# A change to a kernel

A Trainium2 kernel in raw Bass. Each change is traced through the code before it is run; then its result is given, and at the end why.

## The inputs

From the reference program:

~~~python
D_MODEL = 1024
BATCH = 1
SEQ = 256
DEPTH = 2
CHUNK = 64
POOL_WIDTH = D_MODEL // 2
POOL_WINDOWS = (2, 4, 8, 16)
N_POOL_GROUPS = len(POOL_WINDOWS)
POOL_GROUP = POOL_WIDTH // N_POOL_GROUPS
SB_WIDTH = D_MODEL - POOL_WIDTH
SB_HEAD_DIM = 64
SB_HEADS = SB_WIDTH // SB_HEAD_DIM
Q_BLOCK = 128
IN_WIDTH = POOL_WIDTH + 3 * SB_WIDTH
D_FF = 2816
N_EXPERTS = 8
TOP_K = 2
EXPERT_FF = 2816
MOE_BLOCK = 256
N_DENSE = (DEPTH + 1) // 2
N_MOE = DEPTH // 2
DN_ALPHA = (2 * DEPTH) ** 0.25
DN_BETA = (8 * DEPTH) ** -0.25
LN_EPS = 1e-5
HG_HEADS = 4
HG_KDIM = 128
HG_VDIM = 128
HG_CHUNK = 64
ATT_GROUPS = ((128, 1), (512, 4), (2048, 16))
N_GROUPS = 3
ATT_HEADS = 4
ATT_DIM = 128
ROPE_THETA = 500000.0
ROPE_DIM = ATT_DIM // 4
D_FF_2 = 4 * D_MODEL
EPS = 1e-6
HG_QK_W = HG_HEADS * HG_KDIM
HG_V_W = HG_HEADS * HG_VDIM
ATT_W = ATT_HEADS * ATT_DIM
ATT_QKV_W = 3 * N_GROUPS * ATT_W
SPLITS = (HG_QK_W, HG_QK_W, HG_V_W, HG_V_W, ATT_QKV_W, D_MODEL, D_MODEL)
def setup_inputs(seed=0):
    out = dict(first_inputs(seed))
    for name, value in second_inputs(seed + 1).items():
        if name != "x":
            out[name + "_2"] = value
    return out
def setup_inputs(seed=0):
    import zlib
    import numpy as np
    out = dict(_drawn_inputs(seed))
    spreads = {}
    factors = {'norm1_g_2': 5.761, 'hg_lower_bounds_2': 3.783, 'hg_norm_g_2': 7.642}
    for name, (base, spread) in spreads.items():
        noise = np.random.default_rng([zlib.crc32(name.encode()), seed]).standard_normal(out[name].shape)
        drawn = base * np.exp(spread * noise) if base else spread * noise
        out[name] = __import__('jax').numpy.asarray(drawn.astype(out[name].dtype))
    for name, factor in factors.items():
        out[name] = (out[name] * factor).astype(out[name].dtype)
    return out
~~~

## The kernel

This version passes the check below. Parts that the changes do not touch are left out, as marked.

~~~python
from contextlib import ExitStack, contextmanager
import numpy as np
import concourse.bass as bass
from concourse import mybir
F32 = mybir.dt.float32
F32R = mybir.dt.float32r
I8 = mybir.dt.int8
I32 = mybir.dt.int32
ALU = mybir.AluOpType
ACT = mybir.ActivationFunctionType
AX = mybir.AxisListType.X
P = 128
D = 1024
S = 256
TT = S // P
KT = D // P
# ... lines 17 to 48 left out
N_MIXER = 2 * len(MIXER_COLS) + KT
N_FFN = 2 * FT + FT
N_EXPERT = 2 * FT + FT
N_LAYER = 2 * len(LAYER_COLS) + 8 + KT + NT2 + NT2
# ... lines 53 to 82 left out
    half = ROPE_DIM // 2
# ... lines 84 to 95 left out
def tile2(ap):
    return ap.rearrange("p (t n) -> p t n", t=2)
# ... lines 98 to 103 left out
        self.sem, self.n = sem, 0
# ... lines 105 to 107 left out
class Sides:
# ... lines 109 to 112 left out
    def at(self, piece):
        for side in list(self.running):
            if side[0] <= piece and next(side[1], "end") == "end":
# ... lines 116 to 124 left out
def column_loads(w, order):
    return [Load(KT, 256, [(0, 256, w[:, :, n * 256:(n + 1) * 256])]) for n in order]
# ... lines 127 to 137 left out
def mixer_loads(A, layer):
    w = A["w_in"][layer].rearrange("(k p) n -> p k n", p=P)
    return column_loads(w, [c for _, _, c in MIXER_COLS]) + row_loads(A["w_out"][layer], KT)
def all_loads(A):
# ... lines 142 to 148 left out
    for layer in range(DEPTH):
# ... lines 150 to 153 left out
        loads += row_loads(A["w_out_2"][layer], KT)
# ... lines 155 to 162 left out
class Stream:
    def __init__(self, k, name, take, loads, raw, pairs):
# ... lines 165 to 169 left out
        self.cast, self.used = k.sem(name + "cast"), k.sem(name + "used")
# ... lines 171 to 180 left out
class Chip:
    def __init__(self, nc, A, const_at, ctx):
# ... lines 183 to 185 left out
        self.x = [self.sb(n, KT * S, F32R).rearrange("p (k s) -> p k s", k=KT) for n in ("x_high", "x_low")]
# ... lines 187 to 195 left out
        self.banks = [ctx.enter_context(nc.psum_tensor(f"bank{i}", [P, 512], F32))[:, :] for i in range(8)]
# ... lines 197 to 199 left out
        self.used = self.weights.used
# ... lines 201 to 205 left out
    def sem(self, name):
        if name not in self.sems:
            self.sems[name] = self.ctx.enter_context(self.nc.semaphore(name))
        return self.sems[name]
    def shared_const(self, name):
        at, n = self.const_at["shared"][name]
        return self.shared[:, at:at + n]
    def second(self, name):
        at, n = self.const_at["second"][name]
        return self.second_const[:, at:at + n]
    def vec(self, name, layer, n):
        at = self.const_at["vecs"][name] + layer * n
        return self.vecs[:, at:at + n]
    def first_consts(self, const):
        def fc(name):
            at, n = self.const_at["first"][name]
            return const[:, at:at + n]
        self.neg_ge, self.neg_ones, self.before = fc("neg_ge"), fc("neg_ones"), fc("before")
        self.before_bias, self.upto, self.iota = fc("before_bias"), fc("upto"), fc("iota")
        self.inv_count = fc("inv_count").rearrange("p (g s) -> p g s", g=4)
    @contextmanager
    def area(self, name):
        with ExitStack() as stack:
            def take(what, n, a=None, b=None, dt=F32):
                v = stack.enter_context(self.nc.sbuf_tensor(f"{name}_{what}", [P, n], dt))[:, :]
                if b is not None:
                    return v.rearrange("p (a b c) -> p a b c", a=a, b=b)
                return v if a is None else v.rearrange("p (a b) -> p a b", a=a)
            yield take
def sync_weights(k, st, upto):
    q = k.nc.sync
    while st.next_load <= min(upto, st.pieces - 1) // 2:
        i = st.next_load
        before = i - len(st.raw)
        if before >= 0:
            q.wait_ge(st.low_made, 2 * before + 2)
        load = st.loads[i]
        raw = st.raw[i % len(st.raw)].rearrange("p (a b) -> p a b", a=load.rows)
        for lo, hi, src in load.parts:
            q.dma_start(raw[:, :, lo:hi], src).then_inc(st.landed[i % len(st.raw)], 16)
        st.next_load += 1
def scalar_casts(k, st, upto):
    q = k.nc.scalar
    while st.next_cast <= min(upto, st.pieces - 1):
        n = st.next_cast
        raw, high, _ = st.views(n)
        if n % 2 == 0:
            q.wait_ge(st.landed[n // 2 % len(st.raw)], st.landed_count(n // 2))
        if n >= len(st.high):
            q.wait_ge(st.used, n - len(st.high) + 1)
        q.copy(high, raw).then_inc(st.cast, 1)
        st.next_cast += 1
def vector_lows(k, st, upto):
    q = k.nc.vector
    while st.next_low <= min(upto, st.pieces - 1):
        n = st.next_low
        raw, high, low = st.views(n)
        q.wait_ge(st.cast, n + 1)
        q.tensor_tensor(low, raw, high.bitcast(F32), ALU.subtract).then_inc(st.low_made, 1)
        st.next_low += 1
def tensor_piece(k, st):
    n = st.next_piece
    st.next_piece += 1
    k.nc.tensor.wait_ge(st.low_made, n + 1)
    return st.views(n)[1:]
def three(T, out, stationary, moving, start, stop):
# ... lines 272 to 277 stand in the diff
        for kk in range(KT // 2):
            i = half * (KT // 2) + kk
            mine = [v[:, i, j * P:(j + 1) * P] if rows else v[:, i, :] for v in x]
            w = [v[:, kk, :] if rows else v[:, kk, j * P:(j + 1) * P] for v in piece]
            mm = three(k.nc.tensor, out[:, j, :], mine if rows else w, w if rows else mine,
                       start=(i == 0 and j == 0), stop=(i == KT - 1))
    return mm
def row_product(k, piece, x, i, t, tiles, first_bank):
    for half in range(2):
        mm = three(k.nc.tensor, k.banks[first_bank + 2 * t + half], [v[:, i, t * P:(t + 1) * P] for v in x],
                   [v[:, 0, half * 512:(half + 1) * 512] for v in piece], start=(i == 0), stop=(i == tiles - 1))
    return mm
def tensor_tail(k, x, tiles, first_bank, ready):
    T = k.nc.tensor
    pieces = []
    for i in range(tiles - TAIL, tiles):
        pieces.append((i, tensor_piece(k, k.weights)))
        T.wait_ge(*ready(i))
    for i, piece in pieces:
        mm = row_product(k, piece, x, i, 0, tiles, first_bank)
    mm.then_inc(k.sem("half_done"), 1)
    for i, piece in pieces:
        row_product(k, piece, x, i, 1, tiles, first_bank).then_inc(k.used, 1)
def tensor_transposes(k, src, ready):
    T = k.nc.tensor
    ident = k.shared_const("ident")
    for t in range(TT):
        T.wait_ge(*ready[t])
        for g in range(2):
            for i in range(4):
                mm = T.transpose(k.banks[2 * t + g][:, i * P:(i + 1) * P],
                                 src[:, t, (4 * g + i) * P:(4 * g + i + 1) * P], ident)
            mm.then_inc(k.sem("turned"), 1)
def scalar_transposes(k):
    q = k.nc.scalar
    base = 4 * k.transposed
    for b in range(4):
        t, g = divmod(b, 2)
        q.wait_ge(k.sem("turned"), base + b + 1)
        q.copy(k.x[0][:, 4 * g:4 * g + 4, t * P:(t + 1) * P],
               k.banks[b].rearrange("p (k s) -> p k s", k=4)).then_inc(k.sem("x_high_made"), 1)
def vector_transposes(k):
    q = k.nc.vector
    base = 4 * k.transposed
    for b in range(4):
        t, g = divmod(b, 2)
        at = (slice(None), slice(4 * g, 4 * g + 4), slice(t * P, (t + 1) * P))
        q.wait_ge(k.sem("x_high_made"), base + b + 1)
        q.tensor_tensor(k.x[1][at], k.banks[b].rearrange("p (k s) -> p k s", k=4), k.x[0][at].bitcast(F32),
                        ALU.subtract).then_inc(k.sem("x_made"), 1)
def x_ready(k, half):
    return k.sem("x_made"), 4 * k.transposed + 3 + half
def scalar_root(k, src, dst):
    q = k.nc.scalar
    k.roots += 1
    q.wait_ge(k.sem("variance"), k.roots)
    q.activation(dst, src, ACT.Sqrt).then_inc(k.sem("root"), 1)
def scalar_root_ahead(k):
    k.nc.scalar.activation(k.stats[:, 56:57], k.shared_const("ones")[:, 0:1], ACT.Sqrt)
def vector_root(k, v, r):
    V, own = k.nc.vector, k.own_dve
    k.inverted += 1
# ... lines 340 to 376 left out
    for half in range(2):
# ... lines 378 to 382 left out
def vector_residual_norm(k, first_bank, end, gains_ready):
# ... lines 384 to 386 left out
    vector_residual(k, first_bank, 1, (k.used, end))
# ... lines 388 to 399 left out
class MixerArea:
    def __init__(self, take):
        self.uT, self.qT, self.kT = (take(n, 4 * S, 4) for n in ("u", "q", "k"))
        self.v = take("v", TT * 512, TT)
        self.mix = [take(n, KT * S, KT, dt=F32R) for n in ("mix_high", "mix_low")]
# ... lines 405 to 413 left out
def tensor_stick(k, m, layer, w):
    T, done = k.nc.tensor, k.sem("projected")
    z0, z1 = (4, 5) if w == 0 else (6, 7)
    for pair in (w, w + 2):
# ... lines 418 to 421 left out
        for e in range(2):
# ... lines 423 to 426 left out
            mm = T.matmul(z[:, 256:384], k_[:, P:S], q_[:, P:S], start=False, stop=True, skip_group_check=True)
# ... lines 428 to 433 left out
        for e in range(2):
            z = k.banks[(z0, z1)[e]]
            T.matmul(z[:, 0:256], k.neg_ge, sp[:, e, 0:256], start=False, stop=True, skip_group_check=True)
            T.matmul(z[:, P:256], k.neg_ones, sp[:, e, 256:384], start=False, stop=True, skip_group_check=True)
            mm = T.matmul(z[:, 256:384], k.neg_ge, sp[:, e, 256:384], start=False, stop=True, skip_group_check=True)
# ... lines 439 to 445 left out
        for e in range(2):
# ... lines 447 to 449 left out
            mm = T.matmul(y[:, P:S], m.v[:, 1, head * SB_DIM:(head + 1) * SB_DIM], att[:, e, 256:384],
                          start=False, stop=True, skip_group_check=True)
# ... lines 452 to 523 left out
        own.up()
        G.tensor_tensor(dst[:, g:4, lag:S], src[:, g:4, lag:S], src[:, g:4, 0:S - lag], ALU.add).then_inc(own.sem, 1)
        G.wait_ge(own.sem, own.up())
        src = dst
    for g in range(4):
        s_ = m.pooled(g)
        G.tensor_tensor(s_, s_, k.inv_count[:, g, :], ALU.mult).then_inc(own.sem, 1)
        G.wait_ge(own.sem, own.up())
        G.tensor_tensor(s_, s_, m.uT[:, g, :], ALU.subtract).then_inc(k.sem("pooled"), 1)
def tensor_pool(k, m, layer):
    T = k.nc.tensor
    for _ in range(3):
        yield
    T.wait_ge(k.sem("loaded_pool_w"), 16 * (layer + 1))
    for g in range(4):
        T.wait_ge(k.sem("pooled"), 4 * layer + g + 1)
        if g:
            T.wait_ge(k.sem("pool_scaled"), 4 * layer + g)
        T.matmul(k.banks[3][:, 0:256], m.pool_w[:, g, :], m.pooled(g), start=True, stop=True).then_inc(
            k.sem("pool_mapped"), 1)
        yield
        yield
def scalar_pool(k, m, layer):
    A_ = k.nc.scalar
    for _ in range(3):
        yield
    for g in range(4):
        yield
        A_.wait_ge(k.sem("pool_mapped"), 4 * layer + g + 1)
        A_.activation(m.pooled(g), k.banks[3][:, 0:256], ACT.Copy,
                      scale=k.vec("pool_scale", layer, 4)[:, g:g + 1]).then_inc(k.sem("pool_scaled"), 1)
        A_.wait_ge(k.sem("pool_scaled"), 4 * layer + g + 1)
        A_.copy(m.mix[0][:, g, :], m.pooled(g)).then_inc(k.sem("pool_high"), 1)
        yield
def vector_pool(k, m, layer):
    V = k.nc.vector
    for _ in range(3):
        yield
    for g in range(4):
        yield
        V.wait_ge(k.sem("pool_high"), 4 * layer + g + 1)
        V.tensor_tensor(m.mix[1][:, g, :], m.pooled(g), m.mix[0][:, g, :].bitcast(F32), ALU.subtract).then_inc(
            k.sem("pool_low"), 1)
        yield
def mix_ready(k, layer, i):
    if i < 4:
        return k.sem("pool_low"), 4 * layer + i + 1
    pair = i - 4
    return k.sem(f"stick_low{pair % 2}"), 2 * layer + pair // 2 + 1
def mixer_sides(pool, sticks):
    sides = Sides()
    sides.add(4, pool)
    for stick in sticks:
        sides.add(8, stick)
    return sides
def tensor_mixer(k, m, layer):
    T = k.nc.tensor
    sides = mixer_sides(tensor_pool(k, m, layer), [tensor_stick(k, m, layer, w) for w in range(2)])
    T.wait_ge(k.sem("loaded_shared"), 16)
    T.wait_ge(k.sem("loaded_consts"), 32)
    tensor_transposes(k, k.h, [norm_ready(k, t) for t in range(TT)])
# ... lines 585 to 595 stand in the diff
        T.wait_ge(*mix_ready(k, layer, i))
        if i == 0:
            T.wait_ge(k.sem("projected"), 8 * layer + 8)
            T.wait_ge(k.sem("pool_scaled"), 4 * layer + 4)
        for t in range(TT):
            mm = row_product(k, piece, m.mix, i, t, KT, 0)
        mm.then_inc(k.used, 1)
        sides.at(16 + i)
    sides.finish()
    tensor_tail(k, m.mix, KT, 0, lambda i: mix_ready(k, layer, i))
def scalar_mixer(k, m, layer):
    A_, base = k.nc.scalar, AT_MIXER[layer]
    sides = mixer_sides(scalar_pool(k, m, layer), [scalar_stick(k, m, layer, w) for w in range(2)])
    A_.dma_start(m.pool_w, k.A["pool_w"][layer].rearrange("g c d -> c g d")).then_inc(
        k.sem("loaded_pool_w"), 16)
    scalar_gains(k, k.A["ln1_g"][layer:layer + 1, :], k.A["ln1_b"][layer:layer + 1, :])
    scalar_transposes(k)
    if layer == 1:
        A_.wait_ge(k.sem("levels_made"), 1)
    for c, (name, j, _) in enumerate(MIXER_COLS):
        for half in range(2):
            i = 2 * c + half
            scalar_casts(k, k.weights, base + i + PAIRS - 1)
            sides.at(i)
        A_.wait_ge(k.used, base + 2 * c + 2)
        src = tile2(k.banks[c % 3])
        if name == "v":
            A_.copy(m.v[:, :, j * 256:(j + 1) * 256], src).then_inc(k.sem("projected"), 1)
        else:
            dst = {"u": m.uT, "q": m.qT, "k": m.kT}[name][:, 2 * j:2 * j + 2, :]
            A_.activation(dst, src, ACT.Copy, scale=0.125 if name == "q" else 1.0).then_inc(k.sem("projected"), 1)
        if layer == 1 and c == 1:
            scalar_lower_bounds(k)
    for i in range(16, 16 + KT - TAIL):
        scalar_casts(k, k.weights, base + i + PAIRS - 1)
        sides.at(i)
    scalar_casts(k, k.weights, base + N_MIXER)
    sides.finish()
    scalar_residual_norm(k, base + N_MIXER)
def vector_mixer(k, m, layer):
    base = AT_MIXER[layer]
    sides = mixer_sides(vector_pool(k, m, layer), [vector_stick(k, m, layer, w) for w in range(2)])
    vector_transposes(k)
    for i in range(16 + KT - TAIL):
        vector_lows(k, k.weights, base + i + PAIRS - 1)
        sides.at(i)
        if layer == 1 and i == 3:
            vector_lower_bounds(k)
    vector_lows(k, k.weights, base + N_MIXER)
    sides.finish()
    vector_residual_norm(k, 0, base + N_MIXER, (k.sem("loaded_gains"), 32 * (2 * layer + 1)))
def gpsimd_mixer(k, m, layer):
    gpsimd_pool(k, m, layer)
def bound_columns(k):
    at = k.const_at["vecs"]["hg_lb"]
    return k.vecs[:, at:at + 4], k.vecs[:, at + 4:at + 8], k.lbs[:, 16:20], k.lbs[:, 20:24], k.lbs[:, 24:28]
def vector_lower_bounds(k):
    V, own = k.nc.vector, k.own_dve
    lb0, lb1, x_, n_, l_ = bound_columns(k)
    V.tensor_tensor(x_, lb1, lb0, ALU.subtract).then_inc(k.sem("bounds_apart"), 1)
    V.memset(k.lbs[:, 0:4], -1.0e30)
    V.memset(k.lbs[:, 8:12], 0.0)
    V.wait_ge(k.sem("bounds_apart"), 1)
    V.wait_ge(k.sem("bounds_soft"), 1)
    V.scalar_tensor_tensor(out=k.lbs[:, 4:8], in0=x_, scalar=0.0, in1=l_, op0=ALU.min, op1=ALU.subtract).then_inc(
        own.sem, 1)
    V.wait_ge(own.sem, own.up())
    V.tensor_tensor(k.lbs[:, 12:16], k.lbs[:, 4:8], x_, ALU.subtract).then_inc(own.sem, 1)
    V.wait_ge(own.sem, own.up())
def scalar_lower_bounds(k):
    A_, own = k.nc.scalar, k.own_act
    lb0, lb1, x_, n_, l_ = bound_columns(k)
    A_.wait_ge(k.sem("bounds_apart"), 1)
    A_.activation(n_, x_, ACT.Abs).then_inc(own.sem, 1)
    A_.wait_ge(own.sem, own.up())
    A_.activation(l_, n_, ACT.Exp, scale=-1.0).then_inc(own.sem, 1)
    A_.wait_ge(own.sem, own.up())
    A_.activation(l_, l_, ACT.Ln, bias=1.0).then_inc(k.sem("bounds_soft"), 1)
class FfnArea:
    def __init__(self, take):
        self.levels_in = take("levels_in", (len(HG_LEVELS) + 1) * P)
        self.hid = [take(n, FT * S, FT, dt=F32R) for n in ("hid_high", "hid_low")]
        self.gate = [take(f"gate{i}", 512, 2) for i in range(2)]
def tensor_ffn(k, m):
    T = k.nc.tensor
    tensor_transposes(k, k.h, [norm_ready(k, t) for t in range(TT)])
    for j in range(FT // 2):
# ... lines 683 to 693 stand in the diff
        for t in range(TT):
            mm = row_product(k, piece, m.hid, i, t, FT, 4)
        mm.then_inc(k.used, 1)
    tensor_tail(k, m.hid, FT, 4, lambda i: (k.sem("hid_low"), i // 2 + 1))
def scalar_ffn(k, m):
    A_, base = k.nc.scalar, AT_FFN
    A_.wait_ge(*norm_ready(k, 1))
    A_.dma_start(k.second_const, k.A["const_second"]).then_inc(k.sem("loaded_second"), 16)
    A_.dma_start(m.levels_in, k.A["const_levels"]).then_inc(k.sem("loaded_levels"), 16)
    scalar_gains(k, k.A["ln2_g"][0:1, :], k.A["ln2_b"][0:1, :])
    scalar_transposes(k)
    for j in range(FT // 2):
        at = base + 4 * j
        scalar_casts(k, k.weights, at + PAIRS - 1)
        scalar_casts(k, k.weights, at + PAIRS)
        A_.wait_ge(k.used, at + 2)
        if j >= 2:
            A_.wait_ge(k.sem("hid_low"), j - 1)
        A_.activation(m.gate[j % 2], tile2(k.banks[2 * (j % 2)]), ACT.Silu).then_inc(k.sem("gate_out"), 1)
        scalar_casts(k, k.weights, at + PAIRS + 1)
        scalar_casts(k, k.weights, at + PAIRS + 2)
        A_.wait_ge(k.sem("gated"), j + 1)
        A_.copy(m.hid[0][:, 2 * j:2 * j + 2, :], m.gate[j % 2]).then_inc(k.sem("hid_high"), 1)
    for i in range(FT - TAIL):
        scalar_casts(k, k.weights, base + 2 * FT + i + PAIRS - 1)
    scalar_casts(k, k.weights, base + N_FFN)
    scalar_residual_norm(k, base + N_FFN)
def vector_ffn(k, m):
    V, base = k.nc.vector, AT_FFN
    vector_transposes(k)
    for j in range(FT // 2):
        at = base + 4 * j
        vector_lows(k, k.weights, at + PAIRS + 2)
        V.wait_ge(k.used, at + 4)
        V.wait_ge(k.sem("gate_out"), j + 1)
        V.tensor_tensor(m.gate[j % 2], tile2(k.banks[2 * (j % 2) + 1]), m.gate[j % 2], ALU.mult).then_inc(
            k.sem("gated"), 1)
        V.wait_ge(k.sem("hid_high"), j + 1)
        V.tensor_tensor(m.hid[1][:, 2 * j:2 * j + 2, :], m.gate[j % 2], m.hid[0][:, 2 * j:2 * j + 2, :].bitcast(F32),
                        ALU.subtract).then_inc(k.sem("hid_low"), 1)
    for i in range(FT - TAIL):
        vector_lows(k, k.weights, base + 2 * FT + i + PAIRS - 1)
    vector_lows(k, k.weights, base + N_FFN)
    vector_residual_norm(k, 4, base + N_FFN, (k.sem("loaded_gains"), 32 * 2))
def gpsimd_ffn(k, m):
    G = k.nc.gpsimd
    G.wait_ge(k.sem("loaded_levels"), 16)
    G.tensor_copy(k.hg_levels.rearrange("p l s -> p (l s)"), m.levels_in).then_inc(k.sem("levels_made"), 1)
class MoeArea:
    def __init__(self, take):
        self.router = take("router", KT * E, KT)
        self.router_split = take("router_split", KT * 2 * E, KT, dt=F32R)
        self.logits_T = take("logits_T", S)
        self.r = {n: take(n, TT * E, TT) for n in ("logits", "first", "rest", "second", "t0", "t1")}
        self.r.update({n: take(n, TT * (E + 1), TT) for n in ("sel", "gate")})
        self.mx = take("mx", 8)
        self.base = take("base", 2 * TT * (E + 1), 2, TT)
        self.pick, self.pickg = take("pick", TT * P, TT), take("pickg", TT * P, TT)
        self.pickT = [take(f"pickT{i}", TT * P, TT) for i in range(2)]
        self.xs = [[take(f"xs_{n}{i}", KT * SLOTS, KT, dt=F32R) for n in ("high", "low")] for i in range(2)]
        self.y = [take(f"y{i}", D) for i in range(2)]
        self.hidT = [take(n, FT * SLOTS, FT, dt=F32R) for n in ("hidT_high", "hidT_low")]
        self.gate_s, self.hid_s = [take(f"gate_s{i}", 256) for i in range(2)], [take(f"hid_s{i}", 256) for i in range(2)]
        self.total = take("total", TT * D, TT)
def tensor_route(k, m):
    T = k.nc.tensor
    ident, ones = k.shared_const("ident"), k.shared_const("ones")
    tensor_transposes(k, k.h, [norm_ready(k, t) for t in range(TT)])
    T.wait_ge(*x_ready(k, 1))
    T.wait_ge(k.sem("router_low"), 1)
    for i in range(KT):
        for v in k.x:
            mm = T.matmul(k.banks[4][0:2 * E, 0:S], m.router_split[:, i, :], v[:, i, :],
                          start=(i == 0 and v is k.x[0]), stop=(i == KT - 1 and v is k.x[1]))
# ... lines 768 to 770 left out
        mm = T.transpose(k.banks[5][:, t * 2 * E:(t + 1) * 2 * E], m.logits_T[0:2 * E, t * P:(t + 1) * P],
                         ident[0:2 * E, 0:2 * E])
    mm.then_inc(k.sem("logits_turned"), 1)
    T.wait_ge(k.sem("routed"), 1)
    bank, sel = k.banks[5], m.r["sel"]
    T.matmul(bank[:, 0:E], k.upto, sel[:, 0, 0:E], start=True, stop=True)
    T.matmul(bank[:, E:2 * E], k.upto, sel[:, 1, 0:E], start=True, stop=False)
    T.matmul(bank[:, E:2 * E], ones, sel[:, 0, 0:E], start=False, stop=True)
    T.matmul(bank[:, 2 * E:3 * E], ones, sel[:, 0, 0:E], start=True, stop=False)
    T.matmul(bank[:, 2 * E:3 * E], ones, sel[:, 1, 0:E], start=False, stop=True).then_inc(k.sem("ranked"), 1)
# ... lines 781 to 886 left out
def tensor_gather(k, m, u):
    T, n = k.nc.tensor, u.n
    yield
    T.wait_ge(k.sem("picked"), 2 * n + 2)
    for g in range(2):
# ... lines 892 to 899 left out
        for i in range(4):
            for t in range(TT):
                kk = 4 * g + i
                mm = T.matmul(k.banks[6 + g][:, i * P:(i + 1) * P], k.h[:, t, kk * P:(kk + 1) * P], m.pick[:, t, :],
# ... lines 904 to 910 left out
        mm = T.transpose(k.banks[6][:, t * P:(t + 1) * P], m.pickg[:, t, :], k.shared_const("ident"))
# ... lines 912 to 914 left out
def scalar_gather(k, m, u):
# ... lines 916 to 925 left out
    A_.copy(u.pickT, tile2(k.banks[6][:, 0:2 * P])).then_inc(k.sem("pickT_made"), 1)
    yield
def tensor_scatter(k, m, u):
    T, n = k.nc.tensor, u.n
# ... lines 930 to 932 left out
        t, half = divmod(i, 2)
# ... lines 934 to 947 left out
        t, half = divmod(i, 2)
# ... lines 949 to 959 left out
def tensor_expert(k, m, u, sides):
    T, n, st = k.nc.tensor, u.n, u.st
    ident = k.shared_const("ident")
    def turn(j):
        bank = k.banks[2 + j % 2]
# ... lines 965 to 967 left out
        for i in range(2):
            mm = T.transpose(bank[:, i * P:(i + 1) * P], m.hid_s[j % 2][:, i * P:(i + 1) * P], ident)
        mm.then_inc(k.sem("hid_turned"), 1)
    for j in range(FT // 2):
        for part in range(4):
            piece = tensor_piece(k, st)
# ... lines 974 to 977 left out
            for kk in range(2):
                i = 2 * part + kk
                mm = three(T, k.banks[j % 2], [v[:, i, :] for v in u.xs], [v[:, kk, :] for v in piece],
                           start=(i == 0), stop=(i == KT - 1))
            mm.then_inc(st.used, 1)
# ... lines 983 to 987 left out
    for i in range(FT):
        piece = tensor_piece(k, st)
# ... lines 990 to 994 left out
        for half in range(2):
            mm = three(T, k.banks[4 + half], [v[:, i, :] for v in m.hidT],
                       [v[:, 0, half * 512:(half + 1) * 512] for v in piece], start=(i == 0), stop=(i == FT - 1))
        mm.then_inc(st.used, 1)
def scalar_expert(k, m, u, sides):
# ... lines 1000 to 1002 left out
    def turn(j):
        A_.wait_ge(k.sem("hid_turned"), 11 * n + j + 1)
        A_.copy(m.hidT[0][:, 2 * j:2 * j + 2, :], tile2(k.banks[2 + j % 2][:, 0:2 * P])).then_inc(
            k.sem("hidT_high"), 1)
    for j in range(FT // 2):
# ... lines 1008 to 1013 left out
        A_.wait_ge(st.used, base + 4 * j + 4)
# ... lines 1015 to 1021 left out
    A_.wait_ge(st.used, base + N_EXPERT)
    A_.copy(u.y[:, 0:512], k.banks[4]).then_inc(k.sem("y_made_act"), 1)
def vector_expert(k, m, u, sides):
# ... lines 1025 to 1027 left out
    def turn(j):
        at = (slice(None), slice(2 * j, 2 * j + 2))
        V.wait_ge(k.sem("hidT_high"), 11 * n + j + 1)
        V.tensor_tensor(m.hidT[1][at], tile2(k.banks[2 + j % 2][:, 0:2 * P]), m.hidT[0][at].bitcast(F32),
# ... lines 1032 to 1046 left out
    V.wait_ge(st.used, base + N_EXPERT)
# ... lines 1048 to 1136 left out
class LayerArea:
    def __init__(self, take):
# ... lines 1139 to 1142 left out
        self.rope_tmp = tile2(take("rope_tmp", 512)[0:ROPE_DIM, :])
# ... lines 1144 to 1188 left out
    for half in range(2):
        cols = k.h[:, t, half * 512:(half + 1) * 512]
        V.tensor_tensor(cols, cols, k.banks[first_bank + 2 * t + half], ALU.add).then_inc(k.sem("residual"), 1)
def layer_chunks():
    out, seen = [], {True: 0, False: 0}
    for n in range(len(LAYER_COLS)):
        bank = n % (4 if n < 2 else 3 if n < 26 else 2)
        by_dve = n in (0, 1, 4, 5)
        seen[by_dve] += 1
        out.append((bank, by_dve, seen[by_dve]))
    return out
CHUNKS = layer_chunks()
EVICTED = {by: sum(c[1] == by for c in CHUNKS) for by in (True, False)}
def chunk_evicted(k, layer, n):
    _, by_dve, count = CHUNKS[n]
    return k.sem("evicted_dve" if by_dve else "evicted_act"), layer * EVICTED[by_dve] + count
def bank_before(n):
    return max((i for i in range(n) if CHUNKS[i][0] == CHUNKS[n][0]), default=None)
ZF, Q, VH, GH, QK, VA, AB = (0, 1), (2, 3), (4, 5), (6, 7), 8, 20, 26
AT_RECUR, AT_ROPE, AT_ATT = 4, 2 * QK + 2, 2 * AB
def tensor_recurrence(k, a, layer):
    T, n = k.nc.tensor, layer
# ... lines 1211 to 1216 left out
        mm = T.matmul(k.banks[4][:, hh * P:(hh + 1) * P], as4(a.w1)[:, hh, 0:P], as4(a.w1)[:, hh, P:S],
                      start=True, stop=True)
# ... lines 1219 to 1242 left out
    T.wait_ge(*chunk_evicted(k, layer, VH[1]))
# ... lines 1244 to 1248 left out
        mm = T.matmul(o_[:, P:S], a.v[:, 1, cols], a.att[:, hh, 1, :], start=False, stop=True)
    mm.then_inc(k.sem("hg_out"), 1)
    yield
    for half in range(2):
# ... lines 1253 to 1261 left out
def scalar_recurrence(k, a, layer):
    A_, own, n = k.nc.scalar, k.own_act, layer
    def soft(first):
        A_.wait_ge(*first)
        A_.activation(a.w0, a.w0 if first[0] is k.sem("hg_apart") else flat(a.z_f), ACT.Abs).then_inc(own.sem, 1)
# ... lines 1267 to 1296 left out
    for half in range(2):
# ... lines 1298 to 1389 left out
        for half in range(2):
# ... lines 1391 to 1393 left out
    for half in range(2):
# ... lines 1395 to 1413 left out
    T = k.nc.tensor
# ... lines 1415 to 1425 left out
def vector_rope(k, a, layer):
# ... lines 1427 to 1429 left out
    for j in range(12):
# ... lines 1431 to 1436 left out
        V.tensor_tensor(a.rope_tmp, tile2(k.banks[3][0:ROPE_DIM, :]), sin, ALU.mult).then_inc(k.sem("rope_sine"), 1)
# ... lines 1438 to 1442 left out
def tensor_attention(k, a, layer, w):
    T, b0 = k.nc.tensor, 2 + 3 * w
    ident = k.shared_const("ident")
    masked, probs_T = a.masked[w], a.probs_T[w]
    for hd in range(w, ATT_HEADS, 2):
        n = 2 * layer + hd // 2
        if hd == w:
            T.wait_ge(k.sem("rotated"), 12 * (layer + 1))
            T.wait_ge(k.sem("o_hg_low"), layer + 1)
            T.wait_ge(*chunk_evicted(k, layer, VA + 5))
# ... lines 1453 to 1499 left out
            k.sem(f"att_exp{w}"), 1)
        yield
        yield
        yield
        for b in (0, 2):
            A_.wait_ge(k.sem(f"att_turned{w}"), 3 * n + b + 1)
            A_.copy(probs_T[:, 3 * b * P:3 * (b + 1) * P], k.banks[b0 + b][:, 0:384]).then_inc(
                k.sem(f"att_kept_act{w}"), 1)
        yield
        yield
        A_.wait_ge(k.sem(f"att_out{w}"), n + 1)
        A_.copy(a.o_att[0][:, hd, :], k.banks[b0][:, 0:S]).then_inc(k.sem(f"att_high{w}"), 1)
        yield
def vector_attention(k, a, layer, w):
    V, own, b0 = k.nc.vector, k.own_dve, 2 + 3 * w
    scale = float(P) ** -0.5
    masked, probs_T = a.masked[w], a.probs_T[w]
    first, second = masked[:, 0:384], masked[:, 384:1152]
    sec4 = second.rearrange("p (g n s) -> p g n s", g=3, n=2)
    own_mask, prev_mask = (k.second(n).rearrange("p (g s) -> p g s", g=3) for n in ("own_mask", "prev_mask"))
    st = k.stats[:, 48 + 8 * w:56 + 8 * w]
    for hd in range(w, ATT_HEADS, 2):
        n = 2 * layer + hd // 2
        yield
        V.wait_ge(k.sem(f"att_scored{w}"), n + 1)
        if hd == w:
            V.wait_ge(k.sem("o_hg_low"), layer + 1)
        V.scalar_tensor_tensor(out=first.rearrange("p (g s) -> p g s", g=3),
                               in0=k.banks[b0][:, 0:384].rearrange("p (g s) -> p g s", g=3), scalar=scale,
                               in1=own_mask, op0=ALU.mult, op1=ALU.add).then_inc(own.sem, 1)
        got = own.up()
        for b, g0, ng in ((b0 + 1, 0, 2), (b0 + 2, 2, 1)):
            src = k.banks[b][:, 0:ng * S].rearrange("p (g n s) -> p g n s", g=ng, n=2)
            for half, mask in ((0, prev_mask), (1, own_mask)):
                V.scalar_tensor_tensor(out=sec4[:, g0:g0 + ng, half, :], in0=src[:, :, half, :], scalar=scale,
                                       in1=mask[:, g0:g0 + ng, :], op0=ALU.mult, op1=ALU.add).then_inc(own.sem, 1)
                got = own.up()
        V.wait_ge(own.sem, got)
        V.tensor_reduce(st[:, 0:1], first, AX, ALU.max).then_inc(own.sem, 1)
        own.up()
        V.tensor_reduce(st[:, 1:2], second, AX, ALU.max).then_inc(own.sem, 1)
        V.wait_ge(own.sem, own.up())
        V.tensor_scalar(st[:, 2:4], st[:, 0:2], -1.0, None, ALU.mult).then_inc(k.sem(f"att_peak{w}"), 1)
        yield
        yield
        V.wait_ge(k.sem(f"att_exp{w}"), 2 * n + 2)
        V.reciprocal(st[:, 6:8], st[:, 4:6]).then_inc(own.sem, 1)
        V.wait_ge(own.sem, own.up())
        V.tensor_scalar(first, first, st[:, 6:7], None, ALU.mult).then_inc(own.sem, 1)
        own.up()
        V.tensor_scalar(second, second, st[:, 7:8], None, ALU.mult).then_inc(k.sem(f"att_weighed{w}"), 1)
        V.wait_ge(own.sem, own.n)
        yield
        yield
        V.wait_ge(k.sem(f"att_turned{w}"), 3 * n + 2)
        V.tensor_copy(probs_T[:, 3 * P:6 * P], k.banks[b0 + 1][:, 0:384]).then_inc(k.sem(f"att_kept_dve{w}"), 1)
        yield
        yield
        V.wait_ge(k.sem(f"att_high{w}"), n + 1)
        V.tensor_tensor(a.o_att[1][:, hd, :], k.banks[b0][:, 0:S], a.o_att[0][:, hd, :].bitcast(F32),
                        ALU.subtract).then_inc(k.sem(f"att_low{w}"), 1)
        yield
# ... lines 1562 to 1573 stand in the diff
    tensor_transposes(k, src, [norm_ready(k, t) for t in range(TT)])
    sides.add(AT_RECUR, tensor_recurrence(k, a, layer))
    sides.add(AT_ROPE, tensor_rope(k, a, layer))
    for n in range(AB):
        for half in range(2):
            layer_columns(k, layer, n, half)
            sides.at(2 * n + half)
    sides.finish()
def scalar_evict(k, layer, n, dst, fn):
    q = k.nc.scalar
    q.wait_ge(k.used, AT_LAYER[layer] + 2 * n + 2)
    q.activation(dst, tile2(k.banks[CHUNKS[n][0]]), fn).then_inc(k.sem("evicted_act"), 1)
def scalar_layer_first(k, a, layer):
    A_, base = k.nc.scalar, AT_LAYER[layer]
    for i, name in enumerate(("norm1_g_2", "norm2_g_2")):
        A_.wait_ge(*norm_source(k, 1))
        A_.dma_start(k.gains[:, i, :], k.A[name][layer:layer + 1, :].partition_broadcast(P)).then_inc(
            k.sem("loaded_norms"), 16)
    for t in range(TT):
        scalar_rms(k, t, a.xn[:, t, :], norm_source(k, t))
    k.normed += 1
    scalar_transposes(k)
    sides = Sides()
    sides.add(AT_RECUR, scalar_recurrence(k, a, layer))
    for n in range(AB):
        for half in range(2):
            scalar_casts(k, k.weights, base + 2 * n + half + PAIRS - 1)
            sides.at(2 * n + half)
        if n in Q:
            scalar_evict(k, layer, n, a.q[:, 2 * (n - Q[0]):2 * (n - Q[0]) + 2, :], ACT.Silu)
        elif n in GH:
            scalar_evict(k, layer, n, a.g[:, 2 * (n - GH[0]):2 * (n - GH[0]) + 2, :], ACT.Sigmoid)
        elif QK <= n < VA:
            scalar_evict(k, layer, n, a.qkT[:, 2 * (n - QK):2 * (n - QK) + 2, :], ACT.Copy)
        elif VA <= n < AB:
            scalar_evict(k, layer, n, a.v_att[:, :, (n - VA) * 256:(n - VA + 1) * 256], ACT.Copy)
    sides.finish()
    k.normed -= 1
def vector_layer_first(k, a, layer):
    V, base = k.nc.vector, AT_LAYER[layer]
    for t in range(TT):
        vector_rms(k, t, a.xn[:, t, :], k.gains[:, 0, :], (k.sem("loaded_norms"), 32 * (layer + 1)))
    vector_transposes(k)
    sides = Sides()
    sides.add(AT_RECUR, vector_recurrence(k, a, layer))
    sides.add(AT_ROPE, vector_rope(k, a, layer))
    for n in range(AB):
        for half in range(2):
            vector_lows(k, k.weights, base + 2 * n + half + PAIRS - 1)
            sides.at(2 * n + half)
        if n in ZF + VH:
            V.wait_ge(k.used, base + 2 * n + 2)
            src = tile2(k.banks[CHUNKS[n][0]])
            dst = a.z_f[:, 2 * n:2 * n + 2, :] if n in ZF else a.v[:, :, (n - VH[0]) * 256:(n - VH[0] + 1) * 256]
            V.tensor_copy(dst, src).then_inc(k.sem("evicted_dve"), 1)
    sides.finish()
def gpsimd_layer_first(k, a, layer):
    G = k.nc.gpsimd
    G.wait_ge(*norm_ready(k, 1))
    G.memset(a.att[:, :, 0:2, :], 0.0).then_inc(k.sem("hg_cleared"), 1)
def norm_source(k, t):
    if k.residuals == 0:
        return k.sem("normed"), 2 * k.normed - 3 + t
    return k.sem("residual"), 4 * k.residuals - 2 + 2 * t
def branch_pieces(k, src, which, i, sides, at, ready):
    T = k.nc.tensor
    for part in range(2):
        piece = tensor_piece(k, k.weights)
# ... lines 1642 to 1644 left out
        for u in range(4):
            for kk in range(2):
                c = 2 * part + kk
                mm = three(T, k.banks[u // 2][:, (u % 2) * S:(u % 2) * S + S],
                           [v[:, kk, u * P:(u + 1) * P] for v in piece], [v[:, c, :] for v in src],
                           start=(c == 0 and u % 2 == 0), stop=(c == 3))
        mm.then_inc(k.used, 1)
        sides.at(at + part)
def tensor_layer_second(k, a, layer):
    T = k.nc.tensor
# ... lines 1655 to 1657 left out
    for n in range(AB, len(LAYER_COLS)):
        for half in range(2):
# ... lines 1660 to 1662 left out
    for which, src in ((0, a.o_hg), (1, a.o_att)):
        if which:
            sides.finish()
        for i in range(2):
            if which == 0 and i == 0:
                ready = [chunk_evicted(k, layer, len(LAYER_COLS) - 1), (k.sem("o_hg_low"), layer + 1)]
            else:
                ready = [(k.sem("branch_read"), 8 * layer + 4 * which + 2 * i)]
            if which and i == 0:
                ready += [(k.sem(f"att_low{w}"), 2 * layer + 2) for w in range(2)]
            branch_pieces(k, src, which, i, sides, at, ready)
# ... lines 1674 to 1676 left out
    for i in range(KT - TAIL):
        piece = tensor_piece(k, k.weights)
        T.wait_ge(*y_ready(i))
        for t in range(TT):
            mm = row_product(k, piece, k.x, i, t, KT, 4)
        mm.then_inc(k.used, 1)
    tensor_tail(k, k.x, KT, 4, y_ready)
def scalar_layer_second(k, a, layer):
# ... lines 1685 to 1688 left out
    for n in range(AB, len(LAYER_COLS)):
        for half in range(2):
            scalar_casts(k, k.weights, base + 2 * n + half + PAIRS - 1)
            sides.at(2 * n + half)
        if n == AB:
            A_.wait_ge(k.sem("o_hg_low"), layer + 1)
        scalar_evict(k, layer, n, a.gate_ab[:, 2 * (n - AB):2 * (n - AB) + 2, :], ACT.Sigmoid)
    at = 2 * len(LAYER_COLS)
    for which in range(2):
        if which:
            sides.finish()
        for i in range(2):
            for part in range(2):
                scalar_casts(k, k.weights, base + at + PAIRS - 1)
                sides.at(at)
                at += 1
            if which:
                for jj in range(2):
                    n = 4 * layer + 2 * i + jj + 1
                    A_.wait_ge(k.sem("y_summed"), n)
                    tiles = slice(4 * i + 2 * jj, 4 * i + 2 * jj + 2)
                    A_.copy(k.x[0][:, tiles, :], a.gate_ab[:, 8 + 4 * i + 2 * jj:10 + 4 * i + 2 * jj, :]).then_inc(
                        k.sem("y_high"), 1)
    for i in range(KT - TAIL):
        scalar_casts(k, k.weights, base + at + i + PAIRS - 1)
    scalar_casts(k, k.weights, base + at + KT)
def vector_layer_second(k, a, layer):
    V, own, base = k.nc.vector, k.own_dve, AT_LAYER[layer]
    sides = Sides()
    for w in range(2):
        sides.add(AT_ATT, vector_attention(k, a, layer, w))
    for i in range(AT_ATT, 2 * len(LAYER_COLS)):
        vector_lows(k, k.weights, base + i + PAIRS - 1)
        sides.at(i)
    at = 2 * len(LAYER_COLS)
    for which in range(2):
        if which:
            sides.finish()
        for i in range(2):
            for part in range(2):
                vector_lows(k, k.weights, base + at + PAIRS - 1)
                sides.at(at)
                at += 1
            for jj in range(2):
                tiles = slice(4 * i + 2 * jj, 4 * i + 2 * jj + 2)
                gates = a.gate_ab[:, 8 * which + 4 * i + 2 * jj:8 * which + 4 * i + 2 * jj + 2, :]
                V.wait_ge(k.used, base + at)
                V.wait_ge(*chunk_evicted(k, layer, len(LAYER_COLS) - 1))
                V.tensor_tensor(gates, tile2(k.banks[jj]), gates, ALU.mult).then_inc(k.sem("branch_read"), 1)
                if which:
                    n = 4 * layer + 2 * i + jj + 1
                    V.wait_ge(k.sem("branch_read"), 8 * layer + 4 + 2 * i + jj + 1)
                    V.tensor_tensor(gates, gates, a.gate_ab[:, tiles, :], ALU.add).then_inc(k.sem("y_summed"), 1)
                    V.wait_ge(k.sem("y_high"), n)
                    V.tensor_tensor(k.x[1][:, tiles, :], gates, k.x[0][:, tiles, :].bitcast(F32),
                                    ALU.subtract).then_inc(k.sem("y_low"), 1)
    for i in range(KT - TAIL):
        vector_lows(k, k.weights, base + at + i + PAIRS - 1)
    vector_lows(k, k.weights, base + at + KT)
    k.halves += 1
    vector_add(k, 4, 0, (k.sem("half_done"), k.halves))
    vector_add(k, 4, 1, (k.used, base + at + KT))
AT_UP = 2 * len(LAYER_COLS) + 8 + KT
def tensor_mlp(k, m, layer):
    T = k.nc.tensor
    tensor_transposes(k, m.xn, [norm_ready(k, t) for t in range(TT)])
# ... lines 1755 to 1765 stand in the diff
        for t in range(TT):
            mm = row_product(k, piece, m.hid, i, t, NT2, 4)
        mm.then_inc(k.used, 1)
    tensor_tail(k, m.hid, NT2, 4, lambda i: (k.sem("up_low"), 16 * layer + i // 2 + 1))
def scalar_mlp(k, m, layer):
    A_, base = k.nc.scalar, AT_LAYER[layer] + AT_UP
    scalar_root_ahead(k)
    for t in range(TT):
        scalar_rms(k, t, m.xn[:, t, :], norm_source(k, t))
    scalar_casts(k, k.weights, base + PAIRS - 1)
    scalar_transposes(k)
    for j in range(NT2 // 2):
        n = 16 * layer + j
        scalar_casts(k, k.weights, base + 2 * j + PAIRS)
        A_.wait_ge(k.used, base + 2 * j + 2)
        if j >= 2:
            A_.wait_ge(k.sem("up_low"), n - 1)
        A_.activation(m.relu[j % 2], tile2(k.banks[j % 4]), ACT.Relu).then_inc(k.sem("relu"), 1)
        A_.wait_ge(k.sem("squared_up"), n + 1)
        A_.copy(m.hid[0][:, 2 * j:2 * j + 2, :], m.relu[j % 2]).then_inc(k.sem("up_high"), 1)
    for i in range(NT2 - TAIL):
        scalar_casts(k, k.weights, base + NT2 + i + PAIRS - 1)
    scalar_casts(k, k.weights, base + 2 * NT2)
    scalar_root_ahead(k)
def vector_mlp(k, m, layer):
    V, base = k.nc.vector, AT_LAYER[layer] + AT_UP
    for t in range(TT):
        vector_rms(k, t, m.xn[:, t, :], k.gains[:, 1, :], (k.sem("loaded_norms"), 32 * (layer + 1)))
    vector_lows(k, k.weights, base + PAIRS - 1)
    vector_transposes(k)
    for j in range(NT2 // 2):
        n = 16 * layer + j
        vector_lows(k, k.weights, base + 2 * j + PAIRS)
        V.wait_ge(k.sem("up_high"), n + 1)
        V.tensor_tensor(m.hid[1][:, 2 * j:2 * j + 2, :], m.relu[j % 2], m.hid[0][:, 2 * j:2 * j + 2, :].bitcast(F32),
                        ALU.subtract).then_inc(k.sem("up_low"), 1)
    for i in range(NT2 - TAIL):
        vector_lows(k, k.weights, base + NT2 + i + PAIRS - 1)
    vector_lows(k, k.weights, base + 2 * NT2)
    k.halves += 1
    vector_add(k, 4, 0, (k.sem("half_done"), k.halves))
    vector_add(k, 4, 1, (k.used, base + 2 * NT2))
def gpsimd_mlp(k, m, layer):
    G = k.nc.gpsimd
    for j in range(NT2 // 2):
        n = 16 * layer + j
        G.wait_ge(k.sem("relu"), n + 1)
        G.tensor_tensor(m.relu[j % 2], m.relu[j % 2], m.relu[j % 2], ALU.mult).then_inc(k.sem("squared_up"), 1)
def sync_first(k):
    q = k.nc.sync
    for t in range(TT):
        q.dma_start(k.h[:, t, :], k.A["x"][0, t * P:(t + 1) * P, :]).then_inc(k.sem(f"loaded_x{t}"), 16)
def scalar_first(k, const):
    q = k.nc.scalar
    for i, name in enumerate(("ln_in_g", "ln_in_b")):
        q.dma_start(k.gains[:, i, :], k.A[name].partition_broadcast(P)).then_inc(k.sem("loaded_start"), 16)
    q.dma_start(k.shared, k.A["const_shared"]).then_inc(k.sem("loaded_shared"), 16)
    q.dma_start(const, k.A["const_first"]).then_inc(k.sem("loaded_consts"), 16)
    q.dma_start(k.vecs, k.A["vecs"]).then_inc(k.sem("loaded_consts"), 16)
    for t in range(TT):
        scalar_layer_norm(k, t)
# ... lines 1827 to 1947 left out
~~~

## The check

Each version is built for the chip and then run in the instruction-level simulator with its race detector on. The run must end, and the outputs must be finite and agree with the reference within bounds. A version can fail by a data race, a semaphore race, a deadlock, NaN or inf, wrong values, a read of memory that it has not written, or a refusal by the build. The simulator fills memory that was never written with NaN and refuses most reads of bytes that still belong to an earlier tile.

## Change 1, to the kernel above

~~~diff
--- before.py
+++ after.py
@@ -272,6 +272,22 @@
     T.matmul(out, stationary[0], moving[0], start=start, stop=False, skip_group_check=True)
     T.matmul(out, stationary[0], moving[1], start=False, stop=False, skip_group_check=True)
     return T.matmul(out, stationary[1], moving[0], start=False, stop=stop, skip_group_check=True)
+def first_product(k, piece, half, bank):
+    T, out = k.nc.tensor, tile2(k.banks[bank])
+    T.wait_ge(k.sem("x_high_made"), 4 * k.transposed + 3 + half)
+    for j in range(2):
+        for kk in range(KT // 2):
+            i = half * (KT // 2) + kk
+            for w in piece:
+                T.matmul(out[:, j, :], w[:, kk, j * P:(j + 1) * P], k.x[0][:, i, :],
+                         start=(i == 0 and j == 0 and w is piece[0]), stop=False, skip_group_check=True)
+    T.wait_ge(*x_ready(k, half))
+    for j in range(2):
+        for kk in range(KT // 2):
+            i = half * (KT // 2) + kk
+            mm = T.matmul(out[:, j, :], piece[0][:, kk, j * P:(j + 1) * P], k.x[1][:, i, :], start=False,
+                          stop=(i == KT - 1), skip_group_check=True)
+    return mm
 def product(k, piece, x, half, bank, rows):
     out = tile2(k.banks[bank])
     for j in range(2):
@@ -585,11 +601,10 @@
     for c, (name, j, _) in enumerate(MIXER_COLS):
         for half in range(2):
             piece = tensor_piece(k, k.weights)
-            if c == 0:
-                T.wait_ge(*x_ready(k, half))
             if c >= 3 and half == 0:
                 T.wait_ge(k.sem("projected"), 8 * layer + c - 2)
-            product(k, piece, k.x, half, c % 3, name == "v").then_inc(k.used, 1)
+            mm = product(k, piece, k.x, half, c % 3, name == "v") if c else first_product(k, piece, half, 0)
+            mm.then_inc(k.used, 1)
             sides.at(2 * c + half)
     for i in range(KT - TAIL):
         piece = tensor_piece(k, k.weights)
@@ -683,11 +698,13 @@
         for which in range(2):
             for half in range(2):
                 piece = tensor_piece(k, k.weights)
-                if j == 0 and which == 0:
-                    T.wait_ge(*x_ready(k, half))
                 if j >= 2 and half == 0:
                     T.wait_ge(k.sem("gate_out" if which == 0 else "gated"), j - 1)
-                product(k, piece, k.x, half, 2 * (j % 2) + which, False).then_inc(k.used, 1)
+                if j == 0 and which == 0:
+                    mm = first_product(k, piece, half, 0)
+                else:
+                    mm = product(k, piece, k.x, half, 2 * (j % 2) + which, False)
+                mm.then_inc(k.used, 1)
     for i in range(FT - TAIL):
         piece = tensor_piece(k, k.weights)
         T.wait_ge(k.sem("hid_low"), i // 2 + 1)
@@ -1562,12 +1579,12 @@
 def layer_columns(k, layer, n, half):
     T = k.nc.tensor
     piece = tensor_piece(k, k.weights)
-    if n == 0:
-        T.wait_ge(*x_ready(k, half))
     before = bank_before(n)
     if half == 0 and before is not None:
         T.wait_ge(*chunk_evicted(k, layer, before))
-    product(k, piece, k.x, half, CHUNKS[n][0], n in VH or VA <= n < AB).then_inc(k.used, 1)
+    tokens = n in VH or VA <= n < AB
+    mm = product(k, piece, k.x, half, CHUNKS[n][0], tokens) if n else first_product(k, piece, half, 0)
+    mm.then_inc(k.used, 1)
 def tensor_layer_first(k, a, layer, src):
     T = k.nc.tensor
     sides = Sides()
@@ -1755,11 +1772,10 @@
     for j in range(NT2 // 2):
         for half in range(2):
             piece = tensor_piece(k, k.weights)
-            if j == 0:
-                T.wait_ge(*x_ready(k, half))
             if j >= 4 and half == 0:
                 T.wait_ge(k.sem("relu"), 16 * layer + j - 3)
-            product(k, piece, k.x, half, j % 4, False).then_inc(k.used, 1)
+            mm = product(k, piece, k.x, half, j % 4, False) if j else first_product(k, piece, half, 0)
+            mm.then_inc(k.used, 1)
     for i in range(NT2 - TAIL):
         piece = tensor_piece(k, k.weights)
         T.wait_ge(k.sem("up_low"), 16 * layer + i // 2 + 1)
~~~

### Trace

1. Hunks in diff order.
 - Hunk 1 adds `first_product`. It writes PSUM bank `bank` through `tile2`, reads `k.x[0]`, `k.x[1]` and the weight `piece`, and waits on `x_high_made` and later on `x_ready` (semaphore `x_made`).
 - Hunk 2, `tensor_mixer`: the `x_ready` wait for c == 0 goes, and c == 0 calls `first_product(k, piece, half, 0)`, on bank 0.
 - Hunk 3, `tensor_ffn`: the same for j == 0, which == 0, on bank 0.
 - Hunk 4, `layer_columns`: the same for n == 0, on bank 0.
 - Hunk 5, `tensor_mlp`: the same for j == 0, on bank 0.

2. Arithmetic of the new function. `three` issues high·high, high·low and low·high. The first loop runs `for w in piece` against `k.x[0]`, which covers w_high·x_high and w_low·x_high. The second loop adds `piece[0]` times `k.x[1]`, which is w_high·x_low. The same three products are formed per (j, kk), in another order. At half 0, kk runs 0..3 giving i = 0..3; at half 1, i = 4..7. Weights are the stationary operand, matching `rows` False. Whether `MIXER_COLS[0]` and the first layer column are non-"v" columns rests partly on lines left out, but n = 0 is in `ZF`, not in `VH` or VA..AB, and `tensor_ffn` and the MLP pass False.

3. Accumulation flags. `start` is true only for i == 0, j == 0, w being `piece[0]`, so it is the first matmul issued into bank 0. The PSUM page of the Trainium skill says such a matmul clears the written bits of the whole 2 KiB bank over the written quadrants. The j = 1 columns (256..511) are then clear and their first matmul overwrites. This is the idiom of the old `product`, whose start was also (i == 0 and j == 0). The second loop has start False throughout, and half 1 never starts. The flags hold.

4. Readiness of `k.x[0]`. `scalar_transposes` goes b = 0,1,2,3 with t, g = divmod(b, 2) and writes columns t of tiles 4g..4g+3. Half 0 needs tiles 0..3 for both t, which are b = 0 and b = 2, so count 3. The wait is `4 * k.transposed + 3 + half` on `x_high_made`, giving 3 at half 0 and 4 at half 1. That semaphore is incremented by the scalar engine only in the printed lines, once per b, so the count is sound. `k.x[1]` is read after `x_ready`, as formerly. Operand readiness is closed by those two waits.

5. What else did the removed wait protect? `T.wait_ge(*x_ready(k, half))` stood before any matmul into the first bank. At half 0 it required `x_made` >= 4·transposed + 3, meaning the vector engine had finished its subtractions for b = 0, 1, 2. Each of those reads PSUM: `q.tensor_tensor(k.x[1][at], k.banks[b].rearrange(...), k.x[0][at].bitcast(F32), ALU.subtract).then_inc(k.sem("x_made"), 1)`. Bank 0 is thus read by the scalar copy at b = 0 and afterwards by the vector subtraction at b = 0. The transposes write it: `k.banks[2 * t + g]`, t = 0, g = 0. So the old wait also covered the last reader of bank 0.

6. First trip now. Take transposed = 0 as the base. PE transposes fill banks 0, 1, 2, 3 and raise `turned` to 4. ACT copies bank 0 (x_high_made 1), bank 1 (2), bank 2 (3). DVE waits `x_high_made` >= 1 and then reads bank 0. PE waits `x_high_made` >= 3, then its first matmul, with start=True, overwrites bank 0. Is DVE's read of bank 0 ordered before that write? ACT's third increment depends on `turned` and on ACT's own queue; `scalar_transposes` has no wait on `x_made`. DVE's b = 0 read and PE's write share only the ancestor x_high_made 1. The ordering wait, `x_ready`, comes after the first loop of 16 matmuls.

7. Could `tensor_piece` supply the edge by accident? It waits `low_made` >= n + 1, incremented by DVE in `vector_lows`. If DVE made the first piece's low after `vector_transposes`, the wait would imply the b = 0 read was issued earlier on DVE. So each site needs checking.
 - FFN: the piece has index AT_FFN at j = 0. `vector_mixer` ends with `vector_lows(k, k.weights, base + N_MIXER)`, which is inclusive (`while st.next_low <= min(upto, ...)`), and so makes piece base + N_MIXER before the norm. If AT_FFN follows layer 0's mixer directly (the definition is left out), that piece's low precedes `vector_transposes`, and the wait closes nothing.
 - MLP: `vector_lows(k, k.weights, base + PAIRS - 1)` is printed before `vector_transposes(k)`, and the first piece is index `base`, so with PAIRS at least 1 its low is made before the transposes. No edge there, independent of the hidden constants.
 - Layer first: `vector_layer_first` calls `vector_transposes` before its own `vector_lows`, but the preceding stage also casts one past its end, as `vector_mlp`'s `base + 2 * NT2` does for a following layer.
 - Mixer layer 0: the earlier lows are in lines left out.

8. Half 1 in the MLP: the PE waits for `x_high_made` 4, but by then the second loop of half 0 has waited `x_made` 3, which covers the read of bank 0. Only half 0 is exposed, in its first loop.

9. Consequence of the exposure. PE writes bank 0, all 128 partitions, while DVE may be reading the same bank for x_low. The PSUM page of the Trainium skill states that a TensorE write and a VectorE read of one bank and quadrant together raise a collision, and that the hardware does not stall. On timing, DVE may often be ahead, since it needs only count 1 against PE's 3, so values might survive; the missing edge stays regardless. If DVE lagged, x_low would hold product minus x_high, giving wrong values.

10. Remaining places. The increment of `used` still hangs on the last matmul, `mm`, once per piece, so counts are unchanged. In `layer_columns` n = 0 has no `bank_before`, so that wait is untouched. In the FFN the wait for j >= 2 stays. No deadlock: `x_high_made` reaches 4 from ACT without any dependence on the first product. Operands are F32R views in SBUF, as `three` uses, and outputs are PSUM, so the build has no new ground to refuse.

11. Weighing. The counts, flags and operands hold. The fault is bank 0 being written after a wait on the scalar copies only, while the vector subtraction of b = 0 still reads it. In the MLP the printed order rules out an edge through `low_made`. A race detector working from ordering should report this at the first site without an edge, ahead of any value error. The forecast is a data race on PSUM bank 0.

Verdict before the run: it fails with a data race (chance of passing: 5 in 100).

### Result

The version failed with a data race.

~~~text
PsumBankConflict: PSUM bank conflict (core 0): PE WRITE(bank0) and the earlier DVE READ(bank0) both use PSUM bank 0, partitions 0-31, and nothing orders them: the earlier instruction is DVE instruction #25 and engine PE is only synchronized with DVE instructions through #21.
Prior Instruction I-1723 : DVE TensorTensor wait:S[x_high_made]>=1 out=[dt.float32r@x_low_set:[[2048, 128], [256, 4], [1, 128]]] in=[dt.float32@bank0_set:[[512, 128], [1, 512]], dt.float32@x_high_set:[[2048, 128], [256, 4], [1, 128]]] op=AluOpType.subtract  update:S[x_made]++1
Current Instruction I-962 :  PE Matmult wait:S[x_high_made]>=3 out=[dt.float32@bank0_set:[[512, 128], [1, 256]]] in=[dt.float32r@x_high_set:[[2048, 128], [1, 256]], dt.float32r@w_high0_set:[[1024, 128], [1, 128]]] start_tensor_calc=True stop_tensor_calc=False tile_size=(128, 128) tile_position=(0, 0) 
~~~

## Trying a fix

Step 6 found this fault. The message's DVE instruction #25, I-1723, is the b = 0 subtraction; PE's I-962 is the starting matmul behind `x_high_made` >= 3. PE is synchronized with DVE only through #21. The shared `first_product` needs `x_made` one past its base, for all four callers.

~~~diff
--- before.py
+++ after.py
@@ -275,4 +275,5 @@
 def first_product(k, piece, half, bank):
     T, out = k.nc.tensor, tile2(k.banks[bank])
+    T.wait_ge(k.sem("x_made"), 4 * k.transposed + 1)
     T.wait_ge(k.sem("x_high_made"), 4 * k.transposed + 3 + half)
     for j in range(2):
~~~

The first `x_made` increment of a round is carried by the subtraction that reads bank 0, so the start matmul now follows that read; the `x_high_made` wait already covers the scalar copy. Banks 1 to 3 are written only after the full `x_ready` waits. DVE reaches its b = 0 subtraction without the first product, so no cycle arises. No increment or space changes. A second fault in a left-out line is the remaining risk, and a small one. Chance of passing: 93 in 100.

The patched version passed the check.

The run confirms that one wait orders DVE's read of bank 0 before the start matmul and that no second fault shows in the check; the patched version was not run on a chip. The patch orders the read before the write at all four callers, since they share `first_product`; the message shows the fault only in the first round of transposes, where the wait's count is 3. It gives up only the overlap with the b = 0 subtraction: the first loop can still run before the later subtractions. The printed code shows no other place to mend.

## Why change 1 failed

The deciding rule is in the PSUM page of the Trainium skill: TensorE writing and VectorE reading one bank and quadrant together raises a collision that the hardware does not stall for. Before the change, `T.wait_ge(*x_ready(k, half))` stood before the first matmul and so protected bank 0 as well as the operand. Where the two overlap on the chip, the page says that the error is raised and that the colliding read mostly returns wrong data; whether they overlap there is not run.

The trace in hindsight. The forecast was right. Steps 5 and 6 decided it, and both hold; step 6's "the first loop of 16 matmuls" stands on recount: two j, four kk and two w give 16. The message settles the doubt of steps 7 and 11 about an edge through `low_made` for the reported site: none reaches the reader there. Step 7's remarks on the FFN, layer-first and mixer sites rested on left-out lines, as it partly said; its MLP case rested on printed order, given PAIRS of at least 1. Step 9's guess that DVE may often be ahead is not run.

To carry over. When a wait is moved later or swapped for a weaker semaphore, list everything the old count covered, including the last reader of the PSUM bank about to be overwritten, not only the operands to be read.
